# A change to a kernel

A Trainium2 kernel in raw Bass. Each change is traced through the code before it is run; then its result is given, and at the end why.

## The inputs

From the reference program:

~~~python
D_MODEL = 1024
BATCH = 1
SEQ = 1024
DEPTH = 1
D_MIX = D_MODEL
HEAD_DIM = 128
GM_HEADS = 4
GM_WIDTH = GM_HEADS * HEAD_DIM
GM_CHUNK = 128
DN_HEADS = 4
DN_DK = 128
DN_DV = 128
DN_KEY = DN_HEADS * DN_DK
DN_VAL = DN_HEADS * DN_DV
DN_CHUNK = 64
CONV_W = 4
D_IN = 2 * GM_WIDTH + 2 * DN_KEY + 2 * DN_VAL + 2 * DN_HEADS
N_EXPERTS = 32
TOP_K = 4
D_FF = D_MODEL
SWIGLU_LIMIT = 7.0
SWIGLU_ALPHA = 1.702
MOE_BLOCK = 128
EPS = 1e-6
kernel_name = "hymba_gmlp_gdn_moe_layer"
_drawn_inputs = setup_inputs
def setup_inputs(seed: int = 0) -> dict:
    key = jax.random.key(seed)
    ks = jax.random.split(key, 20)
    f32 = jnp.float32
    nrm = lambda k, shape, scale: jax.random.normal(k, shape, f32) * scale
    gain = lambda k, shape: 1.0 + 0.02 * jax.random.normal(k, shape, f32)
    dt = jnp.exp(jax.random.uniform(ks[8], (DEPTH, DN_HEADS), f32, np.log(1e-3), np.log(1e-1)))
    return {
        "x": nrm(ks[0], (BATCH, SEQ, D_MODEL), 1.0),
        "norm_mix_g": gain(ks[1], (DEPTH, D_MODEL)),
        "w_in": nrm(ks[2], (DEPTH, D_MODEL, D_IN), D_MODEL ** -0.5),
        "gm_norm_g": gain(ks[3], (DEPTH, GM_HEADS, HEAD_DIM)),
        "gm_ws": nrm(ks[4], (DEPTH, GM_HEADS, GM_CHUNK, GM_CHUNK), GM_CHUNK ** -0.5),
        "gm_bs": gain(ks[5], (DEPTH, GM_HEADS, GM_CHUNK)),
        "dn_conv_w": nrm(ks[6], (DEPTH, CONV_W, 3 * DN_KEY), CONV_W ** -0.5),
        "dn_a_log": jnp.log(jax.random.uniform(ks[7], (DEPTH, DN_HEADS), f32, 1.0, 16.0)),
        "dn_dt_bias": dt + jnp.log(-jnp.expm1(-dt)),
        "dn_norm_g": gain(ks[9], (DEPTH, DN_DV)),
        "w_out": nrm(ks[10], (DEPTH, D_MIX, D_MODEL), D_MIX ** -0.5),
        "norm_ffn_g": gain(ks[11], (DEPTH, D_MODEL)),
        "router_w": nrm(ks[12], (DEPTH, D_MODEL, N_EXPERTS), D_MODEL ** -0.5),
        "router_b": nrm(ks[13], (DEPTH, N_EXPERTS), 0.01),
        "exp_w_gu": nrm(ks[14], (DEPTH, N_EXPERTS, D_MODEL, 2 * D_FF), D_MODEL ** -0.5),
        "exp_b_gu": nrm(ks[15], (DEPTH, N_EXPERTS, 2 * D_FF), 0.01),
        "exp_w_down": nrm(ks[16], (DEPTH, N_EXPERTS, D_FF, D_MODEL), D_FF ** -0.5),
        "exp_b_down": nrm(ks[17], (DEPTH, N_EXPERTS, D_MODEL), 0.01),
        "final_norm_g": gain(ks[18], (D_MODEL,)),
    }
def setup_inputs(seed=0):
    import zlib
    import numpy as np
    out = dict(_drawn_inputs(seed))
    spreads = {}
    factors = {'gm_norm_g': 2.924, 'exp_b_gu': 8.0, 'exp_b_down': 8.0, 'final_norm_g': 2.9}
    for name, (base, spread) in spreads.items():
        noise = np.random.default_rng([zlib.crc32(name.encode()), seed]).standard_normal(out[name].shape)
        drawn = base * np.exp(spread * noise) if base else spread * noise
        out[name] = __import__('jax').numpy.asarray(drawn.astype(out[name].dtype))
    for name, factor in factors.items():
        out[name] = (out[name] * factor).astype(out[name].dtype)
    return out
~~~

## The kernel

This version passes the check below. Parts that the changes do not touch are left out, as marked.

~~~python
import concourse.bass as bass
from concourse import mybir
from contextlib import ExitStack, contextmanager
D, SEQ, P = 1024, 1024, 128
KT, TT = D // P, SEQ // P
H, W = 4, 512
NE, TOPK, F = 32, 4, 1024
CONV = 4
EPS = 1e-6
LIMIT, ALPHA = 7.0, 1.702
CAP = 256
WIDTHS = (224, 204, 196, 184, 176, 168, 164, 160, 156, 152, 148, 144, 140, 136, 132) + (128,) * 17
TILES = tuple(-(-w // P) for w in WIDTHS)
WIDE = sum(n == 2 for n in TILES)
assert len(WIDTHS) == NE and max(WIDTHS) <= CAP and all(n == 2 for n in TILES[:WIDE])
NMORE = SEQ * TOPK // CAP + NE
STRIDE = SEQ + CAP
U0, V0, Q0, Z0, A0 = 0, W, 2 * W, 5 * W, 6 * W
LROWS = NE * STRIDE
HROWS = SEQ + CAP
T_ANY, T_MAIN, T_MORE = 0, 1, 1 + NE
# ... lines 22 to 26 left out
C_BLK = C_WIDTH + NE
C_HALF, C_EPS = C_BLK + NMORE, C_BLK + NMORE + 1
C_PART = C_EPS + 1
NCST = C_PART + 1
def program(nc, x, norm_mix_g, w_in, gm_norm_g, gm_ws, gm_bs, dn_conv_w, dn_a_log, dn_dt_bias,
# ... lines 32 to 35 left out
    ds = bass.ds
    ctx = ExitStack()
    with ctx:
# ... lines 39 to 41 left out
        def S(name, slot=None):
            key = name if slot is None else f"{name}_{slot}"
            if key not in sems:
                sems[key] = nc.alloc_semaphore(name=key)
            return sems[key]
        cst = sb("cst", [P, NCST])
        ident, tri, ones = cst[:, 0:128], cst[:, 128:256], cst[:, 256:384]
        m0t = cst[:, C_M0T:C_M0T + 128]
        iota_e, width_r = cst[:, C_IOTA:C_IOTA + NE], cst[:, C_WIDTH:C_WIDTH + NE]
        iota_b = cst[:, C_BLK:C_BLK + NMORE]
        def level(l):
            return cst[:, C_LV + 128 * l:C_LV + 128 * (l + 1)]
# ... lines 54 to 62 left out
        NV = CONV * 12 + KT + H + KT
        vT = sb("vT", [P, NV])
        conv_T, mixg_T, bs_T, ffng_T = vT[:, 0:48], vT[:, 48:56], vT[:, 56:60], vT[:, 60:68]
# ... lines 66 to 68 left out
        wsT = sb("wsT", [P, H, P])
# ... lines 70 to 81 left out
        arena = sb("arena", [P, AW])
        used = [0]
        def cut(cols, at=None):
            a = used[0] if at is None else at
            if at is None:
                used[0] += cols
            assert a + cols <= AW, (a, cols)
            return arena[:, a:a + cols]
        def r3(ap, n):
            return ap.rearrange("p (a b) -> p a b", a=n)
        wout = r3(cut(8192), KT)
        mix0 = used[0]
        gm = r3(cut(4096), TT)
        zs = r3(cut(4096), TT)
        big0 = used[0]
        wuvz = r3(cut(KT * 1544), KT)
        qkvT = r3(cut(KT * 1536, big0), 12)
        work0 = used[0]
        yT = r3(cut(8192), KT)
        wq = [r3(cut(2048), KT) for _ in range(2)]
        tmp0 = used[0]
        xn = [cut(1024) for _ in range(2)]
        gv, vsq, vn, gu, gt = [cut(512) for _ in range(5)]
        mixer_end = used[0]
        xr = cut(8192, 0).rearrange("p (t c) -> p t c", t=TT)
        vec_raw = cut(128, mix0 + 5120)
        bgu_raw = r3(cut(512, mix0 + 5248), 4)
        bd_raw = r3(cut(256, mix0 + 5760), 2)
# ... lines 110 to 116 stand in the diff
        mixT = [r3(cut(1024), KT) for _ in range(2)]
        xh = [cut(1024) for _ in range(2)]
        egl = [small[:, 0:4], small[:, 4:8]]
        oss = [small[:, 8:12], small[:, 12:16]]
# ... lines 121 to 134 left out
        wslot = [r3(cut(4096), KT) for _ in range(6)]
# ... lines 136 to 139 left out
        xin = r3(cut(2048), 2)
        xT = r3(cut(2048), KT)
        hT = r3(cut(2048), KT)
        yv = r3(cut(2048), KT)
        yt = r3(cut(2048), 2)
# ... lines 145 to 151 left out
        def bank(n):
            return ps[:, n, :]
# ... lines 154 to 161 left out
        w_in_v = w_in[0].rearrange("(k p) n -> p k n", p=P)
        gu_v = exp_w_gu[0].rearrange("e (k p) (g n) -> e p k g n", p=P, g=2)
        dn_v = exp_w_down[0].rearrange("e (k p) n -> e p k n", p=P)
        def mean_eps(cell, n):
            return nc.vector.tensor_scalar(cell, cell, 1.0 / n, EPS, ALU.mult, ALU.add)
        def rsqrt(cell):
            return nc.gpsimd.tensor_tensor(cell, cell, cst[:, C_HALF:C_HALF + 1].broadcast_to([P, cell.shape[1]]), ALU.pow)
# ... lines 169 to 171 left out
        def _(sp):
            def load_x(t):
                sp.dma_start(xr[:, t, :], x[0, t * P:(t + 1) * P, :]).then_inc(S("x_in", t), 16)
            sp.dma_start(cst[:, 0:C_LV], consts[:, 0:C_LV]).then_inc(S("ident_in"), 16)
# ... lines 176 to 181 left out
            sp.dma_start(cst[:, C_IOTA:NCST], consts[:, C_IOTA:NCST]).then_inc(S("cst_in"), 16)
            for hf in range(2):
                sp.dma_start(wuvz[:, 4 * hf:4 * hf + 4, 0:384], w_in_v[:, 4 * hf:4 * hf + 4, V0:V0 + 384]).then_inc(S("wv_in", hf), 16)
            sp.dma_start(wuvz[:, :, 384:512], w_in_v[:, :, V0 + 384:V0 + W]).then_inc(S("wu_in"), 16)
            sp.dma_start(wuvz[:, :, 512:768], w_in_v[:, :, U0:U0 + 256]).then_inc(S("wu_in"), 16)
# ... lines 187 to 192 left out
            sp.dma_start(wuvz[:, :, 768:1024], w_in_v[:, :, U0 + 256:U0 + W]).then_inc(S("wz_in"), 16)
            sp.dma_start(wuvz[:, :, 1024:1152], w_in_v[:, :, Z0:Z0 + 128]).then_inc(S("wz_in"), 16)
            sp.dma_start(wuvz[:, :, 1152:1544], w_in_v[:, :, Z0 + 128:Z0 + W + 2 * H]).then_inc(S("wab_in"), 16)
# ... lines 196 to 198 left out
            sp.dma_start(cst[:, C_LV:C_IOTA], consts[:, C_LV:C_IOTA]).then_inc(S("levels_in"), 16)
# ... lines 200 to 202 left out
            sp.dma_start(dtb[:], dn_dt_bias[0].partition_broadcast(P)).then_inc(p, 16)
            sp.dma_start(rb[:], router_b[0].partition_broadcast(P)).then_inc(p, 16)
            sp.dma_start(fin_g[:], final_norm_g.partition_broadcast(P)).then_inc(p, 16)
            sp.dma_start(ids_f[:].rearrange("p t j c -> p (t j c)"), tok_rows).then_inc(p, 16)
# ... lines 207 to 216 stand in the diff
            pool.wait_ge(S("cst_in"), 16)
            def x_root(t):
                cell = small[:, 20 + t % 4:21 + t % 4]
                pool.wait_ge(S("x_var"), t + 1)
                rsqrt(cell).then_inc(S("x_rs"), 1)
            x_root(0)
            pool.wait_ge(S("gmg_in"), 16)
            for t in range(TT):
                if t + 1 < TT:
                    x_root(t + 1)
                pool.wait_ge(S("v_var"), t + 1)
                rsqrt(small[:, 16:20]).then_inc(S("v_rs"), 1)
                pool.wait_ge(S("v_rs"), t + 1)
                v.tensor_tensor(heads(vsq), heads(gv), over_cols(small[:, 16:20]), ALU.mult).then_inc(S("vn_a"), 1)
# ... lines 231 to 249 stand in the diff
            pool.wait_ge(S("state_zero"), 1)
        @block.scalar
        def _(act):
            a = nc.scalar
            def x_square(t):
# ... lines 255 to 257 left out
                a.activation(xn[t % 2], xr[:, t, :], ACT.Square, accum_out=small[:, 20 + t % 4:21 + t % 4]).then_inc(S("x_ss"), 1)
            x_square(0)
            for t in range(TT):
# ... lines 261 to 264 left out
                a.activation(gv, flat[:, 2 * 512 + 128:3 * 512 + 128], ACT.Gelu).then_inc(S("gv"), 1)
                act.wait_ge(S("gv"), t + 1)
                a.activation(vsq, gv, ACT.Square).then_inc(S("vsq"), 1)
                act.wait_ge(S("u_proj"), t + 1)
                act.wait_ge(S("gu_free"), t + 1)
                a.activation(gu.rearrange("p (a b) -> p a b", a=2), ps[:, 3:5, 128:384], ACT.Gelu).then_inc(S("gu"), 1)
                act.wait_ge(S("z_proj"), t + 1)
                a.activation(zs[:, t, :], flat[:, 4 * 512 + 384:5 * 512 + 384], ACT.Silu).then_inc(S("z_silu"), 1)
            def decay_exps():
                act.wait_ge(S("ga_y"), 1)
                a.activation(bx_all[:], g_all[:], ACT.Abs)
                a.activation(small[:, 24:28], alog[:], ACT.Exp)
                act.drain()
                a.activation(bx_all[:], bx_all[:], ACT.Exp, scale=-1.0)
                a.activation(be_all[:], ab[:, :, H:2 * H], ACT.Exp, scale=-1.0)
                act.drain()
                a.activation(bx_all[:], bx_all[:], ACT.Ln, bias=1.0)
# ... lines 282 to 320 stand in the diff
            pe.wait_ge(S("ident_in"), 16)
            pe.wait_ge(S("ps_zero"), 1)
            pe.wait_ge(S("vec_in"), 16 * 4)
            t_.transpose(ps[:, 3, 0:NV], vec_raw[0:NV, :], ident[0:NV, 0:NV]).then_inc(S("vec_T"), 1)
            def parameters():
                pe.wait_ge(S("par_in"), 16 * 3)
                for q in range(2):
                    t_.transpose(ps[:, 4, q * P:(q + 1) * P], bd_raw[:, q, :], ident)
                for q in range(4):
                    t_.transpose(ps[:, 5, q * P:(q + 1) * P], bgu_raw[:, q, :], ident)
                for h in range(H):
                    last = t_.transpose(ps[:, 6, h * P:(h + 1) * P], ws_raw[:, h, :], ident)
                last.then_inc(S("par_T"), 1)
            def x_columns(t):
                pe.wait_ge(S("xn"), t + 1)
                for hf in range(2):
                    q = 2 * t + hf
                    if q >= 3:
                        pe.wait_ge(S("xT_free"), q - 2)
# ... lines 340 to 345 stand in the diff
                for n, (bk, to, c0, width) in enumerate(PIECES):
                    if t == 0 and n == 1:
                        pe.wait_ge(S("vec_done"), 1)
                        pe.wait_ge(S("wu_in"), 32)
# ... lines 350 to 354 left out
                    if t:
                        if n < 2:
                            pe.wait_ge(S("gv"), t)
                        if n == 1 or n == 2:
                            pe.wait_ge(S("gu"), t)
                        if n >= 2:
                            pe.wait_ge(S("z_silu"), t)
                        if n == 3:
                            pe.wait_ge(S("ab_sb"), t)
                    for k in range(KT):
                        if n == 0 and k % 4 == 0:
                            pe.wait_ge(S("wv_in", k // 4), 16)
                        last = t_.matmul(bank(bk)[:, to:to + width], yT[:, k, t * P:(t + 1) * P], wuvz[:, k, c0:c0 + width],
                                         start=(k == 0), stop=(k == KT - 1))
                    last.then_inc(S(("v_half", "v_proj", "u_proj", "z_proj")[n]), 1)
                    if n == 1 and t + 1 < TT:
# ... lines 371 to 407 stand in the diff
            v.memset(ps[:], 0.0).then_inc(S("ps_zero"), 1)
            dve.wait_ge(S("vec_T"), 1)
            v.tensor_copy(vT[:], ps[:, 3, 0:NV])
            dve.drain()
            for n in ("gv_free", "gu_free", "gt_free", "vn_free", "vec_done"):
                dve.sem_inc(S(n), 1)
            def parameters():
# ... lines 415 to 417 left out
                v.tensor_tensor(wsT[:], heads(bank(6)), over_heads(tri), ALU.mult)
                dve.drain()
                dve.sem_inc(S("par_done"), 1)
            def x_scale(t):
                cell = small[:, 20 + t % 4:21 + t % 4]
                dve.wait_ge(S("x_ss"), t + 1)
                mean_eps(cell, D).then_inc(S("x_var"), 1)
                dve.wait_ge(S("x_rs"), t + 1)
                v.tensor_scalar(xn[t % 2], xr[:, t, :], cell, None, ALU.mult).then_inc(S("xn"), 1)
            def x_out(t):
                for hf in range(2):
                    q = 2 * t + hf
# ... lines 430 to 435 stand in the diff
                if t + 1 < TT:
                    x_scale(t + 1)
# ... lines 438 to 443 stand in the diff
                mean_eps(small[:, 16:20], P).then_inc(S("v_var"), 1)
                dve.wait_ge(S("z_silu"), t + 1)
                v.tensor_copy(ab[:, t, :], bank(5)[:, 384:392]).then_inc(S("ab_sb"), 1)
                dve.wait_ge(S("gate_ps"), t + 1)
                v.tensor_tensor(heads(gt), heads(bank(6)), over_cols(bs_T), ALU.add)
                dve.drain()
                dve.wait_ge(S("gu"), t + 1)
                v.tensor_tensor(gm[:, t, :], gt, gu, ALU.mult).then_inc(S("gate_done"), 1)
# ... lines 452 to 461 stand in the diff
                v.tensor_tensor(g_all[:], ab[:, :, 0:H], dtb[:].unsqueeze(1).broadcast_to([P, TT, H]), ALU.add)
                dve.drain()
                dve.sem_inc(S("ga_y"), 1)
                dve.wait_ge(S("ga_exp"), 1)
                v.tensor_scalar(g_all[:], g_all[:], 0.0, None, ALU.max)
                v.tensor_scalar(be_all[:], be_all[:], 1.0, None, ALU.add)
                v.tensor_scalar(small[:, 24:28], small[:, 24:28], -1.0, None, ALU.mult)
                dve.drain()
                v.tensor_tensor(g_all[:], g_all[:], bx_all[:], ALU.add)
# ... lines 471 to 503 stand in the diff
            dve.wait_ge(S("gates_done"), 1)
        projections.close()
        nc.clear_and_free_semaphores(list(sems.values()))
# ... lines 507 to 511 left out
        def cols(c):
            return slice(c * P, (c + 1) * P)
        def h_cols(c):
            return qkvT[:, 0:KT, cols(c)]
        @block.sync
        def _(sp):
# ... lines 518 to 523 left out
            sp.dma_start(h_dram[SEQ:HROWS, :], pad_zeros).then_inc(S("list_pad"), 16)
            sp.dma_start(h2_dram[SEQ:HROWS, :], pad_zeros).then_inc(S("list_pad"), 16)
# ... lines 526 to 545 left out
        def _(pool):
            v = nc.gpsimd
            def start(i):
                for s in (range(2) if i == 0 else (1, 0)):
# ... lines 550 to 553 left out
                    v.tensor_tensor(heads(QD[s]), heads(QD[s]), qkvT[:, 0:4, cols(c)], ALU.mult).then_inc(S("QD", s), 1)
            def first_u(i):
                for s in range(2):
# ... lines 557 to 559 left out
                    v.tensor_tensor(heads(Um[s]), over_heads(ident), heads(Um[s]), ALU.subtract).then_inc(S("U0", s), 1)
# ... lines 561 to 607 left out
        def _(act):
            a = nc.scalar
            def start(i):
                for s in (range(2) if i == 0 else (1, 0)):
# ... lines 612 to 615 left out
                    a.activation(egl[s], heads(bank(b0))[:, :, P - 1], ACT.Exp).then_inc(S("egl", s), 1)
                    a.activation(QD[s], bank(b0), ACT.Exp).then_inc(S("EB", s), 1)
                    act.wait_ge(S("dD", s), i + 1)
                    a.activation(EV[s], EV[s], ACT.Exp).then_inc(S("E_exp", s), 1)
# ... lines 620 to 624 left out
            def hT_copy(i, s, banks=(1, 5)):
                act.wait_ge(S("hT_ps", s), i + 1)
                for half, bk in enumerate(banks):
                    last = a.activation(h_cols(2 * i + s)[:, 4 * half:4 * half + 4, :], heads(bank(bk)), ACT.Copy)
                last.then_inc(S("hT_sb", s), 1)
            def logits(i, s):
                act.wait_ge(S("lg_ps", s), i + 1)
                act.wait_ge(S("h_rs", s), i + 1)
                a.activation(lg[s], bank(4 * s + 1)[:, 0:NE], ACT.Copy, scale=small[:, 28 + s:29 + s]).then_inc(S("lg_sb", s), 1)
# ... lines 634 to 637 left out
            def gate_exp(i, s):
                act.wait_ge(S("rel", s), i + 1)
                a.activation(gx[s][:, 0:TOPK], gx[s][:, 0:TOPK], ACT.Exp, accum_out=gx[s][:, TOPK:TOPK + 1]).then_inc(S("rel_exp", s), 1)
            def finish(i):
# ... lines 642 to 644 left out
                for s in range(2):
                    act.wait_ge(S("vt", s), i + 1)
                    for h in range(H):
                        last = a.activation(vb[s][:, h * P:(h + 1) * P], bank(4 * s + 3)[:, h * P:(h + 1) * P], ACT.Copy,
                                            scale=be_all[:, 2 * i + s, h:h + 1])
                    last.then_inc(S("vb", s), 1)
                for s in range(2):
                    act.wait_ge(S("kt", s), i + 1)
                    for h in range(H):
                        last = a.activation(kbg[s][:, h * P:(h + 1) * P], bank(4 * s)[:, h * P:(h + 1) * P], ACT.Copy,
                                            scale=bx_all[:, 2 * i + s, h:h + 1])
                    last.then_inc(S("kbg", s), 1)
                for l in range(2, LEVELS):
                    for s in range(2):
                        act.wait_ge(S("TU", s), 5 * i + l - 1)
                        a.activation(Um[s], bank(4 * s), ACT.Copy).then_inc(S("Uc", s), 1)
# ... lines 661 to 667 left out
                for s in range(2):
                    act.wait_ge(S("wT", s), i + 1)
                    a.activation(nW[s], bank(4 * s + 3), ACT.Copy, scale=-1.0).then_inc(S("nwT", s), 1)
                for s in range(2):
                    act.wait_ge(S("vnew", s), i + 1)
                    a.activation(EV[s], bank(4 * s), ACT.Copy).then_inc(S("vn_sb", s), 1)
# ... lines 674 to 693 left out
        def _(pe):
            t_ = nc.tensor
# ... lines 696 to 722 left out
            def ranks(i, s):
                pe.wait_ge(S("mask", s), i + 1)
                t_.matmul(bank(4 * s)[:, 0:NE], tri, msk[s], start=True, stop=True)
                t_.matmul(bank(4 * s)[:, NE:2 * NE], ones, msk[s], start=True, stop=True).then_inc(S("rank_ps", s), 1)
# ... lines 727 to 887 left out
            t_.matmul(bank(7)[:, 0:NE], ones[0:NE, :], by_rank, start=True, stop=True).then_inc(S("order_ps"), 1)
        @block.vector
        def _(dve):
# ... lines 891 to 907 left out
            def chunk(i):
                for s in range(2):
# ... lines 910 to 914 left out
                    v.tensor_tensor(heads(Tm[s]), heads(Tm[s]), over_heads(ident), ALU.add).then_inc(S("Tl", s), 1)
# ... lines 916 to 918 left out
                for l in range(1, LEVELS):
# ... lines 920 to 922 left out
                    for s in range(2):
# ... lines 924 to 928 left out
                        if l < LEVELS - 1:
                            dve.wait_ge(S("TP", s), 5 * i + l)
                            v.tensor_tensor(Tm[s], Tm[s], bank(b0 + 3), ALU.subtract).then_inc(S("Tl", s), 1)
                        else:
                            dve.wait_ge(S("PU", s), i + 1)
                            v.tensor_tensor(Um[s], Um[s], bank(b0), ALU.subtract).then_inc(S("Ul", s), 1)
# ... lines 935 to 968 left out
            def best_four(i, s):
# ... lines 970 to 974 left out
                v.tensor_scalar(gx[s][:, 0:TOPK], best[s][:, 0:TOPK], best[s][:, 0:1], None, ALU.subtract).then_inc(S("rel", s), 1)
# ... lines 976 to 982 left out
                v.tensor_reduce(msk[s], oh[s].rearrange("p j e -> p e j"), AX.X, ALU.add).then_inc(S("mask", s), 1)
            def rows_of(i, s):
# ... lines 985 to 1001 left out
                dve.sem_inc(S("dest", s), 1)
# ... lines 1003 to 1051 left out
        def each_more(eng, first, last):
            left = eng.value_load(tab[0:1, T_ANY:T_ANY + 1], min_val=0, max_val=CAP)
# ... lines 1054 to 1060 left out
        LAST = NE - 1
# ... lines 1062 to 1125 left out
        def _(pool):
            v = nc.gpsimd
            def gather(to, lrow, b, tiles):
# ... lines 1129 to 1131 left out
                pool.sem_inc(S("gathering"), 1)
                for j in range(tiles):
                    pool.indirect_dma_start(xin[:, j, :], None, h2_dram,
                                            bass.IndirectOffsetOnAxis(ap=to[:, j, 0:1], axis=0)).then_inc(S("xin", j), 16)
# ... lines 1136 to 1138 left out
            def scatter(rows, b, n):
                pool.wait_ge(S("yt"), b + 1)
                pool.sem_inc(S("scattering"), 1)
                for j in range(-(-n // P)):
                    p = min(P, n - j * P)
                    pool.indirect_dma_start(h_dram, bass.IndirectOffsetOnAxis(ap=rows[0:p, j, 0:1], axis=0),
                                            yt[0:p, j, :], None, compute_op=ALU.add).then_inc(S("y_out"), 16)
# ... lines 1146 to 1186 left out
            pool.indirect_dma_start(out[0], bass.IndirectOffsetOnAxis(ap=last_rows[:, 0, 0:1], axis=0), yt[:, 0, :], None,
                                    bounds_check=SEQ - 1, oob_is_err=False).then_inc(S("last_out"), 16)
# ... lines 1189 to 1196 left out
            def all_again():
                pool.sem_inc(S("exp_end"), 1)
                for q in range(2):
                    tile_roots(q, 1)
            with each_more(pool, last_sums, all_again) as i:
# ... lines 1202 to 1206 left out
                pool.sem_inc(S("more_stored"), 1)
        @block.scalar
        def _(act):
            a = nc.scalar
            def sigmoid(b, n, between=lambda m: None):
                for m in range(8):
                    act.wait_ge(S("gmn", m % 2), 4 * b + m // 2 + 1)
                    a.activation(sg[m % 2][:, 0:n], gmn[m % 2][:, 0:n], ACT.Sigmoid, scale=ALPHA).then_inc(S("sg", m % 2), 1)
# ... lines 1215 to 1223 left out
            def evict(wide, n, bias):
                for d in range(8):
                    act.wait_ge(S("down", d % 2), 4 * wide + d // 2 + 1)
                    if d % 4 == 3:
                        act.sem_inc(S("w_used", 4 + d // 4), 1)
                    if d == 7:
                        act.sem_inc(S("hT_free"), 1)
                    a.activation(yv[:, d, 0:n], bank(6 + d % 2)[:, 0:n], ACT.Identity, bias=bias[:, 16 + d:17 + d]
                                 ).then_inc(S("yv"), 1)
            for r in range(NE):
# ... lines 1234 to 1238 left out
                else:
                    for q in range(2):
                        act.wait_ge(S("yt_ps", q), tiles_to(r + 1))
                        act.sem_inc(S("w_used", 4 + q), 1)
                        if r == LAST:
                            act.wait_ge(S("last_h"), q + 1)
                            half = slice(512 * q, 512 * (q + 1))
                            a.activation(hj[:, half], yt[:, 1, half], ACT.Square, accum_out=small[:, 40 + q:41 + q]
                                         ).then_inc(S("l_ss"), 1)
                    act.sem_inc(S("hT_free"), 1)
            act.wait_ge(S("more_ready"), 1)
            def all_again():
                act.sem_inc(S("exp_end"), 1)
# ... lines 1252 to 1258 left out
        def _(pe):
            t_ = nc.tensor
            for g in range(6):
                pe.sem_inc(S("w_used", g), 1)
            pe.sem_inc(S("hT_free"), 1)
# ... lines 1264 to 1335 left out
            with each_more(pe, lambda: None, lambda: pe.sem_inc(S("exp_end"), 1)) as i:
# ... lines 1337 to 1344 left out
        def _(dve):
# ... lines 1346 to 1349 left out
            for m in range(4):
                dve.sem_inc(S("gu_bank", m), 1)
            for r in range(2):
                dve.sem_inc(S("tr_bank", r), 1)
            dve.sem_inc(S("banks_free"), 1)
            def plan_more():
# ... lines 1356 to 1414 left out
                dve.sem_inc(S("more_ready"), 1)
            def rows_in(before, tiles):
# ... lines 1417 to 1421 left out
                dve.sem_inc(S("xin_free"), 1)
            def rows_out(j, before, of):
                for r in range(2):
                    dve.wait_ge(S("yt_ps", r), before + (j + 1))
                    v.tensor_scalar(yt[:, j, 512 * r:512 * (r + 1)], bank(6 + r), of[:, j, 1:2], None, ALU.mult).then_inc(S("tr_bank", r), 1)
# ... lines 1427 to 1430 left out
            def clamps(b, n, of, between):
                for m in range(8):
                    r = m % 2
                    dve.wait_ge(S("gu_ps", m % 4), 2 * b + m // 4 + 1)
                    if m % 2 == 1:
                        dve.sem_inc(S("w_used", m // 2), 1)
                    if m >= 2:
                        dve.wait_ge(S("hT"), 8 * b + m - 1)
                    v.tensor_scalar(gmn[r][:, 0:n], bank(m % 4)[:, 0:n], of[:, m:m + 1], LIMIT, ALU.add, ALU.min).then_inc(S("gmn", r), 1)
# ... lines 1440 to 1447 left out
            def rows_out_narrow(r):
                dve.wait_ge(S("y_out"), 16 * tiles_to(r))
                dve.wait_ge(S("bd_in", r % 2), 16 * ((r - WIDE) // 2 + 1))
                for q in range(2):
                    half = yt[:, 0, 512 * q:512 * (q + 1)]
# ... lines 1453 to 1495 left out
            gate = rec[LAST % 3][:, 0, 1:2]
            def last_half(q):
                half = slice(512 * q, 512 * (q + 1))
# ... lines 1499 to 1586 left out
~~~

## The check

Each version is built for the chip and then run in the instruction-level simulator with its race detector on. The run must end, and the outputs must be finite and agree with the reference within bounds. A version can fail by a data race, a semaphore race, a deadlock, NaN or inf, wrong values, a read of memory that it has not written, or a refusal by the build. The simulator fills memory that was never written with NaN and refuses most reads of bytes that still belong to an earlier tile.

## Change 1, to the kernel above

~~~diff
--- before.py
+++ after.py
@@ -110,7 +110,14 @@
         ws_raw = r3(cut(512, mix0 + 6016), H)
         cb = [cut(CONV - 1 + SEQ, tmp0 + 1028 * s) for s in range(2)]
         cacc = [cut(1024, tmp0 + 2056 + 1024 * s) for s in range(2)]
-        usq = cut(8192, 0).rearrange("p (u c) -> p u c", u=2 * KT)
+        HALF, KH = SEQ // 2, KT // 2
+        tB = [r3(cut(2048, 2048 * n), KH) for n in range(3)]
+        usq = [r3(cut(1024, 6144 + 1024 * s), 2) for s in range(2)]
+        sA = [r3(cut(512, big0 + 1024 * 11), KH), r3(cut(512, big0 + 1024 * 11 + 512), KH), r3(cut(512, big0 + 1024 * 10 + 512), KH)]
+        def w_part(u, k, s):
+            return wq[u % 2][:, KH * k:KH * (k + 1), P * s:P * (s + 1)]
+        def y_part(k, half):
+            return yT[:, KH * k:KH * (k + 1), HALF * half:HALF * (half + 1)]
         used[0] = work0
         Pm, nW, EV, QD, LT, AT, Tm, Um, kbg, ke, vb = [[cut(512) for _ in range(2)] for _ in range(11)]
         Sm = cut(512)
@@ -207,10 +214,9 @@
             sp.dma_start(rw[:], router_w[0].rearrange("(k p) e -> p k e", p=P)).then_inc(p, 16)
             for u in range(2):
                 sp.dma_start(wq[u], w_in_v[:, :, Q0 + 256 * u:Q0 + 256 * (u + 1)]).then_inc(S("wq_in", u), 16)
-            with sp.Fori(1, 3) as i:
-                for s in range(2):
-                    sp.wait_ge(S("wq_used", s), i)
-                    sp.dma_start(wq[s], w_in_v[:, :, ds(512 * i + (256 * s + Q0), 256)]).then_inc(S("wq_in", s), 16)
+            for u in range(2, 6):
+                sp.wait_ge(S("prod"), 7 * (u - 1))
+                sp.dma_start(wq[u % 2], w_in_v[:, :, Q0 + 256 * u:Q0 + 256 * (u + 1)]).then_inc(S("wq_in", u % 2), 16)
         @block.gpsimd
         def _(pool):
             v = nc.gpsimd
@@ -231,19 +237,43 @@
                 pool.wait_ge(S("vn_a"), t + 1)
                 pool.wait_ge(S("vn_free"), t + 1)
                 v.tensor_tensor(vn, vsq, gmg[:], ALU.mult).then_inc(S("vn"), 1)
+            def weight_sums(u):
+                a11, a12, a21, a22 = w_part(u, 0, 0), w_part(u, 1, 0), w_part(u, 0, 1), w_part(u, 1, 1)
+                pool.wait_ge(S("wq_in", u % 2), 16 * (u // 2) + 16)
+                if u:
+                    pool.wait_ge(S("prod"), 7 * u - 2)
+                v.tensor_tensor(sA[0], a21, a22, ALU.add).then_inc(S("sum"), 1)
+                pool.wait_ge(S("sum"), 4 * u + 1)
+                v.tensor_tensor(sA[1], sA[0], a11, ALU.subtract).then_inc(S("sum"), 1)
+                v.tensor_tensor(a21, a11, a21, ALU.subtract).then_inc(S("sum"), 1)
+                pool.wait_ge(S("sum"), 4 * u + 2)
+                if u:
+                    pool.wait_ge(S("prod"), 7 * u)
+                v.tensor_tensor(sA[2], a12, sA[1], ALU.subtract).then_inc(S("sum"), 1)
+            def squares(c):
+                s, u = c % 2, c // 2
+                if u:
+                    pool.wait_ge(S("unit", s), u)
+                for hf in range(2):
+                    pool.wait_ge(S("silu", s), u + 1 if s else 2 * u + hf + 1)
+                    cell = qkvT[:, c, 512 * hf:512 * (hf + 1)]
+                    v.tensor_tensor(usq[s][:, hf, :], cell, cell, ALU.mult).then_inc(S("usq", s), 1)
+            pool.wait_ge(S("z_proj"), TT)
+            pool.wait_ge(S("xn"), TT)
+            weight_sums(0)
             pool.wait_ge(S("late_in"), 16 * 7)
             pool.wait_ge(S("vec_done"), 1)
             v.tensor_tensor(rw[:], rw[:], over_cols(ffng_T, NE), ALU.mult).then_inc(S("rw_gain"), 1)
             pool.wait_ge(S("z_silu"), 8)
             v.tensor_tensor(zs.rearrange("p t (h c) -> p (t h) c", h=H), zs.rearrange("p t (h c) -> p (t h) c", h=H),
                             over_heads(dng[:], TT * H), ALU.mult).then_inc(S("z_gain"), 1)
-            pool.wait_ge(S("xn"), TT)
-            for c in range(KT):
-                pool.wait_ge(S("silu", c % 2), c // 2 + 1)
-                for hf in range(2):
-                    cell = qkvT[:, c, 512 * hf:512 * (hf + 1)]
-                    v.tensor_tensor(usq[:, 2 * c + hf, :], cell, cell, ALU.mult).then_inc(S("usq"), 1)
-            pool.wait_ge(S("silu", 0), 6)
+            for u in range(6):
+                if u + 1 < 6:
+                    weight_sums(u + 1)
+                if u < 4:
+                    squares(2 * u + 1)
+                    squares(2 * u)
+            pool.wait_ge(S("silu", 0), 12)
             pool.wait_ge(S("silu", 1), 6)
             v.memset(Sm, 0.0).then_inc(S("state_zero"), 1)
             pool.wait_ge(S("z_gain"), 1)
@@ -282,39 +312,44 @@
                 act.drain()
                 act.sem_inc(S("ga_exp"), 1)
             def norm_roots(c):
+                s, u = c % 2, c // 2
                 for hf in range(2):
-                    act.wait_ge(S("uss", c % 2), c - c % 2 + hf + 1)
-                    a.activation(usq[:, 2 * c + hf, :], bank(4 + 2 * (c % 2) + hf), ACT.Ln, bias=cst[:, C_EPS:C_EPS + 1]
-                                 ).then_inc(S("uss_log", c % 2), 1)
+                    act.wait_ge(S("uss", hf), 2 * u + 1 + (1 - s))
+                    a.activation(usq[s][:, hf, :], bank(6 + hf), ACT.Ln, bias=cst[:, C_EPS:C_EPS + 1]
+                                 ).then_inc(S("uss_log", hf), 1)
                 act.drain()
                 for hf in range(2):
-                    a.activation(usq[:, 2 * c + hf, :], usq[:, 2 * c + hf, :], ACT.Exp, scale=-0.5).then_inc(S("urs"), 1)
+                    last = a.activation(usq[s][:, hf, :], usq[s][:, hf, :], ACT.Exp, scale=-0.5)
+                last.then_inc(S("urs", s), 1)
+            def silu_half(u, hf):
+                act.wait_ge(S("cacc", 0), 2 * u + hf + 1)
+                half = slice(512 * hf, 512 * (hf + 1))
+                a.activation(qkvT[:, 2 * u, half], cacc[0][:, half], ACT.Silu).then_inc(S("silu", 0), 1)
+            def silu_second(u):
+                act.wait_ge(S("cacc", 1), u + 1)
+                a.activation(qkvT[:, 2 * u + 1, :], cacc[1], ACT.Silu).then_inc(S("silu", 1), 1)
             act.wait_ge(S("gate_done"), 8)
-            act.wait_ge(S("pad_zero"), 1)
-            for c in range(12):
-                s = c % 2
-                for hf in range(2):
-                    act.wait_ge(S(f"qkv_proj{hf}", s), c // 2 + 1)
-                    a.activation(cb[s][:, CONV - 1 + 512 * hf:CONV - 1 + 512 * (hf + 1)], bank(2 * s + hf), ACT.Copy
-                                 ).then_inc(S("cb", s), 1)
-                if s:
-                    act.sem_inc(S("wq_used", c // 2 % 2), 1)
-                if 1 <= c <= KT:
-                    norm_roots(c - 1)
-                if c == 11:
-                    for hf in range(2):
-                        act.wait_ge(S("cacc", s), c // 2 + hf + 1)
-                        last = a.activation(qkvT[:, c, 512 * hf:512 * (hf + 1)], cacc[s][:, 512 * hf:512 * (hf + 1)], ACT.Silu)
-                    last.then_inc(S("silu", s), 1)
+            for u in range(6):
+                if u:
+                    silu_second(u - 1)
+                act.wait_ge(S("prod"), 7 * u + 1)
+                a.activation(cb[1][:, CONV - 1:CONV - 1 + 512], bank(7 * u % 6), ACT.Copy).then_inc(S("p1_sb"), 1)
+                if u == 0:
+                    decay_exps()
                 else:
-                    act.wait_ge(S("cacc", s), c // 2 + 1)
-                    a.activation(qkvT[:, c, :], cacc[s], ACT.Silu).then_inc(S("silu", s), 1)
-                if c == 0:
-                    decay_exps()
-                if c == 10:
+                    silu_half(u - 1, 1)
+                if 1 <= u <= 4:
+                    norm_roots(2 * u - 1)
+                silu_half(u, 0)
+                if 1 <= u <= 4:
+                    norm_roots(2 * u - 2)
+                if u == 5:
                     act.wait_ge(S("gc_ready"), 1)
                     a.activation(sub_all[:], g_all[:], ACT.Exp)
                     a.activation(bx_all[:], gc_all[:], ACT.Exp).then_inc(S("ga_egc"), 1)
+            act.wait_ge(S("sum"), 24)
+            silu_second(5)
+            silu_half(5, 1)
         @block.tensor
         def _(pe):
             t_ = nc.tensor
@@ -340,6 +375,13 @@
                     for k in range(4):
                         last = t_.transpose(bank((0, 1, 7)[q % 3])[:, k * P:(k + 1) * P], xn[t % 2][:, (4 * hf + k) * P:(4 * hf + k + 1) * P], ident)
                     last.then_inc(S("xT"), 1)
+            def gate(t):
+                pe.wait_ge(S("vn"), t + 1)
+                pe.wait_ge(S("gt_free"), t + 1)
+                for h in range(H):
+                    last = t_.matmul(bank(6)[:, h * P:(h + 1) * P], wsT[:, h, :], vn[:, h * P:(h + 1) * P],
+                                     start=True, stop=True)
+                last.then_inc(S("gate_ps"), 1)
             x_columns(0)
             for t in range(TT):
                 pe.wait_ge(S("xT_free"), 2 * t + 2)
@@ -371,37 +413,61 @@
                         x_columns(t + 1)
                     if t == 0 and n == 0:
                         parameters()
-                pe.wait_ge(S("vn"), t + 1)
-                pe.wait_ge(S("gt_free"), t + 1)
-                for h in range(H):
-                    last = t_.matmul(bank(6)[:, h * P:(h + 1) * P], wsT[:, h, :], vn[:, h * P:(h + 1) * P],
-                                     start=True, stop=True)
-                last.then_inc(S("gate_ps"), 1)
-            pe.wait_ge(S("gu"), TT)
-            pe.wait_ge(S("z_silu"), TT)
-            pe.wait_ge(S("ab_sb"), TT)
-            for c in range(12):
-                s, w = c % 2, c // 2 % 2
-                if s == 0:
-                    pe.wait_ge(S("wq_in", w), 16 * (c // 4) + 16)
-                if c >= 2:
-                    pe.wait_ge(S("cb", s), c - s)
+                if t + 1 < TT:
+                    gate(t)
+            def product(u, p, left, right):
+                to = bank((7 * u + p) % 6)
+                for k in range(KH):
+                    last = t_.matmul(to, left[:, k, :], right[:, k, :], start=(k == 0), stop=(k == KH - 1))
+                last.then_inc(S("prod"), 1)
+                return last
+            def square_sums(c):
+                s, u = c % 2, c // 2
                 for hf in range(2):
-                    for k in range(KT):
-                        last = t_.matmul(bank(2 * s + hf), wq[w][:, k, s * P:(s + 1) * P],
-                                         yT[:, k, 512 * hf:512 * (hf + 1)], start=(k == 0), stop=(k == KT - 1))
-                    last.then_inc(S(f"qkv_proj{hf}", s), 1)
-                if 1 <= c <= KT:
-                    n, o = c - 1, (c - 1) % 2
-                    pe.wait_ge(S("usq"), 2 * n + 2)
-                    if n >= 2:
-                        pe.wait_ge(S("uss_log", o), n - o)
-                    for hf in range(2):
-                        t_.matmul(bank(4 + 2 * o + hf), ones, usq[:, 2 * n + hf, :], start=True, stop=True).then_inc(S("uss", o), 1)
-                if c == KT + 1:
+                    pe.wait_ge(S("usq", s), 2 * u + hf + 1)
+                    if c != 1:
+                        pe.wait_ge(S("uss_log", hf), 2 * u + (1 - s))
+                    t_.matmul(bank(6 + hf), ones, usq[s][:, hf, :], start=True, stop=True).then_inc(S("uss", hf), 1)
+            for u in range(6):
+                pe.wait_ge(S("wq_in", u % 2), 16 * (u // 2) + 16)
+                if u:
+                    pe.wait_ge(S("p_add"), 7 * u - 6)
+                product(u, 0, w_part(u, 0, 0), y_part(0, 0))
+                if u:
+                    pe.wait_ge(S("p_add"), 7 * u - 5)
+                product(u, 1, w_part(u, 1, 0), y_part(1, 0))
+                if u == 0:
+                    gate(TT - 1)
+                    pe.wait_ge(S("gv"), TT)
+                    pe.wait_ge(S("gu"), TT)
+                    pe.wait_ge(S("z_silu"), TT)
+                    pe.wait_ge(S("ab_sb"), TT)
+                    pe.wait_ge(S("t_sums"), 4)
+                else:
+                    pe.wait_ge(S("p_add"), 7 * u - 4)
+                if 1 <= u <= 4:
+                    square_sums(2 * u - 1)
+                if u == 5:
                     pe.wait_ge(S("g_ready"), 1)
-                    pe.wait_ge(S("uss_log", 1), KT)
+                    pe.wait_ge(S("uss_log", 0), 8)
                     t_.matmul(bank(6)[:, 0:TT * H], tri, g_all[:].rearrange("p t h -> p (t h)"), start=True, stop=True).then_inc(S("gc_ps"), 1)
+                pe.wait_ge(S("sum"), 4 * u + 2)
+                product(u, 2, sA[1], tB[1])
+                if u:
+                    pe.wait_ge(S("p_add"), 7 * u - 1)
+                else:
+                    pe.wait_ge(S("t_sums"), 5)
+                pe.wait_ge(S("sum"), 4 * u + 3)
+                product(u, 3, w_part(u, 0, 1), y_part(0, 1))
+                if 1 <= u <= 4:
+                    square_sums(2 * u - 2)
+                product(u, 4, sA[0], tB[0])
+                if u:
+                    pe.wait_ge(S("p_add"), 7 * u)
+                product(u, 5, w_part(u, 1, 1), tB[2])
+                pe.wait_ge(S("sum"), 4 * u + 4)
+                pe.wait_ge(S("p1_sb"), u + 1)
+                product(u, 6, sA[2], y_part(1, 1))
         @block.vector
         def _(dve):
             v = nc.vector
@@ -430,6 +496,15 @@
                     dve.wait_ge(S("xT"), q + 1)
                     v.tensor_tensor(yT[:, 4 * hf:4 * hf + 4, t * P:(t + 1) * P], heads(bank((0, 1, 7)[q % 3])),
                                     over_cols(mixg_T[:, 4 * hf:4 * hf + 4]), ALU.mult).then_inc(S("xT_free"), 1)
+            def column_sums(t):
+                at = slice((t - TT // 2) * P, (t - TT // 2 + 1) * P)
+                b11, b12, b21, b22 = y_part(0, 0)[:, :, at], y_part(0, 1)[:, :, at], y_part(1, 0)[:, :, at], y_part(1, 1)[:, :, at]
+                dve.drain()
+                v.tensor_tensor(tB[0][:, :, at], b12, b11, ALU.subtract)
+                dve.drain()
+                v.tensor_tensor(tB[1][:, :, at], b22, tB[0][:, :, at], ALU.subtract)
+                dve.drain()
+                v.tensor_tensor(tB[2][:, :, at], tB[1][:, :, at], b21, ALU.subtract).then_inc(S("t_sums"), 1)
             x_scale(0)
             x_out(0)
             for t in range(TT):
@@ -438,6 +513,8 @@
                     x_out(t + 1)
                 if t == 0:
                     parameters()
+                if t >= TT // 2:
+                    column_sums(t)
                 dve.wait_ge(S("vsq"), t + 1)
                 v.tensor_reduce(small[:, 16:20], heads(vsq), AX.X, ALU.add)
                 dve.drain()
@@ -452,10 +529,11 @@
                 dve.drain()
                 for n in ("gv_free", "gu_free", "gt_free", "vn_free"):
                     dve.sem_inc(S(n), 1)
+            dve.wait_ge(S("z_proj"), TT)
+            v.tensor_tensor(y_part(0, 1), y_part(1, 1), y_part(0, 1), ALU.subtract).then_inc(S("t_sums"), 1)
             for s in range(2):
                 v.memset(cb[s][:, 0:CONV - 1], 0.0)
             dve.drain()
-            dve.sem_inc(S("pad_zero"), 1)
             def decays():
                 dve.wait_ge(S("levels_in"), 16)
                 dve.wait_ge(S("late_in"), 16 * 7)
@@ -471,33 +549,57 @@
                 v.reciprocal(be_all[:], be_all[:])
                 dve.drain()
                 v.tensor_tensor(g_all[:], g_all[:], small[:, 24:28].unsqueeze(1).broadcast_to([P, TT, H]), ALU.mult).then_inc(S("g_ready"), 1)
-            def conv(c):
+            def conv(c, to, n):
                 s = c % 2
-                if c >= 2:
-                    dve.wait_ge(S("silu", s), c // 2)
-                for to, n in ((0, SEQ),) if c < 11 else ((0, 512), (512, 512)):
-                    dve.wait_ge(S("cb", s), c - s + (1 if to + n < SEQ else 2))
-                    acc = cacc[s][:, to:to + n]
-                    v.tensor_scalar(acc, cb[s][:, to:to + n], conv_T[:, c:c + 1], None, ALU.mult)
-                    for j in range(1, CONV):
-                        dve.drain()
-                        last = v.scalar_tensor_tensor(acc, cb[s][:, to + j:to + j + n], conv_T[:, 12 * j + c:12 * j + c + 1],
-                                                      acc, ALU.mult, ALU.add)
-                    last.then_inc(S("cacc", s), 1)
+                dve.drain()
+                acc = cacc[s][:, to:to + n]
+                v.tensor_scalar(acc, cb[s][:, to:to + n], conv_T[:, c:c + 1], None, ALU.mult)
+                for j in range(1, CONV):
+                    dve.drain()
+                    last = v.scalar_tensor_tensor(acc, cb[s][:, to + j:to + j + n], conv_T[:, 12 * j + c:12 * j + c + 1],
+                                                  acc, ALU.mult, ALU.add)
+                last.then_inc(S("cacc", s), 1)
             def normalise(c):
+                s, u = c % 2, c // 2
+                dve.wait_ge(S("urs", s), u + 1)
                 for hf in range(2):
-                    dve.wait_ge(S("urs"), 2 * c + hf + 1)
                     cell = qkvT[:, c, 512 * hf:512 * (hf + 1)]
-                    v.scalar_tensor_tensor(cell, cell, P ** -0.5 if c < H else 1.0, usq[:, 2 * c + hf, :], ALU.mult, ALU.mult)
-            for c in range(12):
-                conv(c)
-                if c == 0:
+                    last = v.scalar_tensor_tensor(cell, cell, P ** -0.5 if c < H else 1.0, usq[s][:, hf, :], ALU.mult, ALU.mult)
+                last.then_inc(S("unit", s), 1)
+            lo, hi = slice(CONV - 1, CONV - 1 + 512), slice(CONV - 1 + 512, CONV - 1 + 1024)
+            def combine(u, p, to, of, op=ALU.add):
+                dve.wait_ge(S("prod"), 7 * u + p + 1)
+                v.tensor_tensor(to, of, bank((7 * u + p) % 6), op).then_inc(S("p_add"), 1)
+            for u in range(6):
+                first, second = cb[0], cb[1]
+                dve.wait_ge(S("p1_sb"), u + 1)
+                combine(u, 1, first[:, lo], second[:, lo])
+                if u == 0:
                     decays()
-                if 1 <= c <= KT:
-                    normalise(c - 1)
-                if c == 10:
+                else:
+                    dve.wait_ge(S("silu", 0), 2 * u - 1)
+                conv(2 * u, 0, 512)
+                combine(u, 2, first[:, hi], second[:, lo])
+                dve.drain()
+                combine(u, 3, second[:, hi], first[:, hi])
+                if 1 <= u <= 4:
+                    normalise(2 * u - 1)
+                if u == 5:
                     dve.wait_ge(S("gc_ps"), 1)
                     v.tensor_copy(gc_all[:].rearrange("p t h -> p (t h)"), bank(6)[:, 0:TT * H]).then_inc(S("gc_ready"), 1)
+                dve.drain()
+                combine(u, 4, first[:, hi], first[:, hi])
+                combine(u, 5, second[:, lo], second[:, hi], ALU.subtract)
+                combine(u, 4, second[:, hi], second[:, hi])
+                if u:
+                    dve.wait_ge(S("silu", 1), u)
+                conv(2 * u + 1, 0, SEQ)
+                combine(u, 6, first[:, hi], first[:, hi])
+                if u:
+                    dve.wait_ge(S("silu", 0), 2 * u)
+                conv(2 * u, 512, 512)
+                if 1 <= u <= 4:
+                    normalise(2 * u - 2)
             dve.wait_ge(S("ga_egc"), 1)
             v.scalar_tensor_tensor(sub_all[:], sub_all[:], -1.0, be_all[:], ALU.mult, ALU.mult)
             v.tensor_tensor(bx_all[:], bx_all[:], be_all[:], ALU.mult).then_inc(S("gates_done"), 1)
~~~

### Trace

1. The diff, hunk by hunk.
   - Layout: `usq` shrinks to two 1024-column slots at 6144. `tB[0..2]` take arena 0..6144. `sA[0..2]` lie at big0+11264, +11776 and +10752. `w_part` and `y_part` are views.
   - SP: `wq` reloads wait on `prod`, not `wq_used`.
   - Pool: `weight_sums` (`sum`) and `squares` (`usq_s`, `unit_s`).
   - ACT: only product 0 is copied out (`p1_sb`). The even chunks' Silu comes in halves, and `norm_roots` uses banks 6 and 7.
   - PE: `gate(7)` is delayed, seven products per `u` go to bank (7u+p)%6, and `square_sums` is new.
   - DVE: `column_sums` (`t_sums`), `y_part(0,1)` overwritten, `combine` (`p_add`), new conv order. `pad_zero` is gone.

2. Algebra. Pool makes S1=a21+a22, S2=S1-a11, S3=a11-a21 (in place over a21) and S4=a12-S2. DVE makes T1=b12-b11, T2=b22-T1, T4=T2-b21 and T3=b22-b12. The products are a11b11, a12b21, S2T2, S3T3, S1T1, a22T4 and S4b22.
   `combine` gives first.lo=P0+P1, first.hi=P0+P2, second.hi=that+P3 and first.hi+=P4. Then second.lo=second.hi-P5, second.hi+=P4 and first.hi+=P6. Those are the four Winograd quadrants. The subtract is `of` minus bank, the required sign. Shapes: left [128,128], right [128,512], four k steps each, one bank of output.

3. Does `column_sums` overwrite x that is still needed? At t=4 it writes columns 0..127 of every 512 block in 0..6144, touching xr tiles 0..5. `x_scale(5)` ran earlier in that iteration, after `x_ss`≥5+1, so ACT's read of tile 5 was over, and `dve.drain()` precedes the first write. Tiles 6 and 7 start at 6144, outside `tB`. yT for token tile 4 came from `x_out(4)` one iteration earlier. At t=7, `x_out(7)` was in iteration 6. Closed. `usq` takes 6144..8192 only after Pool's `xn`≥8.

4. T3 overwrites `y_part(0,1)`. The preceding `dve.wait_ge(S("z_proj"), TT)` puts it after every projection read of yT. PE products 0 and 1 read other quarters. Product 3 waits `t_sums`≥5; product 2 waits ≥4. The in-place operand names the same elements, so each is read before it is written.

5. `sA` lies inside `wuvz` (12352 columns from big0). `pool.wait_ge(S("z_proj"), TT)` comes first. For u=1, `prod`≥5 means product 4 of u=0 has read sA[0], and also product 2 has read sA[1]. `prod`≥7 before S4 covers sA[2]. For u=5 the values are 33 and 35. S2 waits `sum`≥4u+1 for S1, and S4 waits ≥4u+2, as the Trainium skill's GPSIMD engine reference wants a semaphore where another core's bytes are read; here the partitions also match. S3 overwrites a21 only after S1 has completed.

6. `wq` reload: u=2 waits `prod`≥7, u=5 waits ≥28, each being all products of u-2. Product 6 waited `sum`≥4u+4, so Pool's reads are over too. The next increment on `wq_in` therefore follows both consumers' waits on the old value; no wait can be met by a mix.

7. PSUM banks. Product n reuses bank n%6 of product n-6. For u=1, p0 uses bank 1, formerly (0,1), wait `p_add`≥1. For p1, (0,2), ≥2. For p2, (0,3), ≥3. For p3, (0,4), which is read twice, at adds four and six: wait 7-1=6. For p4, (0,5) is add five, covered. For p5, (0,6), ≥7. For p6, (1,0), `p1_sb`≥2. At u=5 the same formulas give 29, 30, 31, 34, 35. For u=0, banks 0 and 1 were freed by `xT_free`≥16. Banks 2..5 are freed by `gv`, `gu`, `z_silu` and `ab_sb`, all waited before product 2. No bank conflict.

8. cb and cacc. Removing `pad_zero` leaves the pads written and read by DVE, with a drain between. ACT's copy into cb[1].lo for u follows `silu_second(u-1)`, which waits `cacc_1`≥u, so conv's reads are over. cacc[0] first half: `silu_0`≥2u-1; u=1 gives 1, which is `silu_half(0,0)`. Second half: ≥2u. cacc[1]: `silu_1`≥u. On DVE, combine 2 to combine 3 has a drain, as do combine 3 to combine 4/5 and combine 4 to combine 6 (inside conv). Combine 1 of the next u rewrites cb[0][512:515], while the last conv step reads 515..1026, so not even those meet. cacc over `vn`: `gate_ps`≥8 was waited by DVE.

9. Norm chain, order c=1,0,3,2,5,4,7,6. `uss` per half counts 1,2,3,...,8. `norm_roots` waits 2u+1+(1-s): 1,2,3,4, final 8. PE waits `uss_log` at c=0:1, c=3:2, c=2:3, c=6:7. `usq[s]` is rewritten by `squares` after `unit`≥u. The gc matmul into bank 6 waits `uss_log_0`≥8. Every count matches.

10. Is there a cycle? Pool's first pass needs `prod`≥5 and ≥7, all in u=0, none of which needs squares. Then `squares(1)` needs `silu_second(0)`, and `squares(0)` needs `silu_half(0,1)`, which ACT reaches after product (1,0). PE's `square_sums(1)` then proceeds, and ACT roots 1. DVE `normalise(1)` sits after `conv(2,0,512)`, which is what ACT's `silu_half(1,0)` needs. PE's `square_sums(0)` follows product 3, needing only u=0 adds and `sum`≥7. Pool's next `prod`≥12 comes after it. The middle trips repeat this shift. At u=5 gc needs `g_ready` and root 6, both earlier. `gate(7)` depends on nothing behind the first two products. No cycle.

11. Tail: `silu_half(5,0)` writes qkvT[10][0:512], clear of sA[2] at column 512 of it. `silu_second(5)` has `sum`≥24 and `cacc_1`≥6, after add five of u=5, so products 0..5 are done and sA[0], sA[1] free. `silu_half(5,1)` follows combine 6, freeing sA[2]. The `Sm` memset over wq[1] waits `silu_0`≥12 and `silu_1`≥6.

12. Operands: Pool touches only SBUF, each DVE add has one PSUM input, and ACT copies PSUM to fp32 SBUF. Float32 Winograd adds a few roundings, small beside ordinary bounds, though a near tie in the top four could shift.

13. No fault was found. The riskiest new access is the second read of product 4's bank, closed by `pe.wait_ge(S("p_add"), 7 * u - 1)`; next is `tB` over xr, closed by the `x_ss` wait and drain. The forecast is a pass, with rounding at the router as the residual risk.

Verdict before the run: it passes the check (chance of passing: 87 in 100).

### Result

The version passed the check.

## Why change 1 passed

A near version failed with a data race:

~~~text
RaceCondition: Single-core race (core 0)
WRITE(arena) without proper synchronization with prior op READ(arena) which is PE instruction #376, but this WRITE is only synchronized with PE instructions through #371. The current op is SDMA packets on HWDGE queue of SP (qSPDynamicHW) engines 0,1,2,3,4,5,6,7,8,9,10,11,12,13,14,15 (#35 on engine 0).
Prior Instruction I-1013 :  PE Matmult wait:S[sum]>=3 out=[dt.float32@ps_set+1536:[[4096, 128], [1, 512]]] in=[dt.float32@arena_set+29248:[[45632, 128], [1, 512]], dt.float32@arena_set+37056:[[45632, 128], [1, 128]]] start_tensor_calc=True stop_tensor_calc=False tile_size=(128, 128) tile_position=(0, 0) 
[cut]
~~~

From that version to this one:

~~~diff
--- before.py
+++ after.py
@@ -114,5 +114,5 @@
         tB = [r3(cut(2048, 2048 * n), KH) for n in range(3)]
         usq = [r3(cut(1024, 6144 + 1024 * s), 2) for s in range(2)]
-        sA = [r3(cut(512, big0 + 1024 * 11), KH), r3(cut(512, big0 + 1024 * 11 + 512), KH), r3(cut(512, big0 + 1024 * 10), KH)]
+        sA = [r3(cut(512, big0 + 1024 * 11), KH), r3(cut(512, big0 + 1024 * 11 + 512), KH), r3(cut(512, big0 + 1024 * 10 + 512), KH)]
         def w_part(u, k, s):
             return wq[u % 2][:, KH * k:KH * (k + 1), P * s:P * (s + 1)]
@@ -215,8 +215,7 @@
             for u in range(2):
                 sp.dma_start(wq[u], w_in_v[:, :, Q0 + 256 * u:Q0 + 256 * (u + 1)]).then_inc(S("wq_in", u), 16)
-            with sp.Fori(1, 3) as i:
-                for s in range(2):
-                    sp.wait_ge(S("wq_used", s), i)
-                    sp.dma_start(wq[s], w_in_v[:, :, ds(512 * i + (256 * s + Q0), 256)]).then_inc(S("wq_in", s), 16)
+            for u in range(2, 6):
+                sp.wait_ge(S("prod"), 7 * (u - 1))
+                sp.dma_start(wq[u % 2], w_in_v[:, :, Q0 + 256 * u:Q0 + 256 * (u + 1)]).then_inc(S("wq_in", u % 2), 16)
         @block.gpsimd
         def _(pool):
@@ -349,4 +348,5 @@
                     a.activation(sub_all[:], g_all[:], ACT.Exp)
                     a.activation(bx_all[:], gc_all[:], ACT.Exp).then_inc(S("ga_egc"), 1)
+            act.wait_ge(S("sum"), 24)
             silu_second(5)
             silu_half(5, 1)
@@ -469,5 +469,4 @@
                 pe.wait_ge(S("p1_sb"), u + 1)
                 product(u, 6, sA[2], y_part(1, 1))
-                pe.sem_inc(S("wq_used", u % 2), 1)
         @block.vector
         def _(dve):
@@ -589,4 +588,5 @@
                     dve.wait_ge(S("gc_ps"), 1)
                     v.tensor_copy(gc_all[:].rearrange("p t h -> p (t h)"), bank(6)[:, 0:TT * H]).then_inc(S("gc_ready"), 1)
+                dve.drain()
                 combine(u, 4, first[:, hi], first[:, hi])
                 combine(u, 5, second[:, lo], second[:, hi], ALU.subtract)
~~~

The weak spot is reloading a `wq` slot while queued matmuls still read it. In this version SP waits `sp.wait_ge(S("prod"), 7 * (u - 1))`, and `prod` rises through `last.then_inc(S("prod"), 1)` on the last matmul of each product. For `u` = 2 the value 7 means that all seven products of `u` = 0 are complete, among them the four that read `wq[0]` (0, 1, 3 and 5).

The near version instead waited on `wq_used`, raised by `pe.sem_inc(S("wq_used", u % 2), 1)` after product 6. The rule is the Trainium skill's, on its PSUM page: a sequencer instruction's increment waits only for dispatch of earlier matmuls, while an increment attached to the matmul fires on completion.

The message fits. The named matmul waits `sum` >= 3, writes offset 1536 (bank 3), and reads arena 29248, the start of `y_part(0, 1)`, and arena 37056, which is `wq[0]` at 36928 plus 128, or `w_part(0, 0, 1)`. That is the first matmul of product 3 for `u` = 0. The racing write is SP's DMA, likely the reload for `u` = 2, since the message does not name its address. It was ordered with PE only through #371, short of #376.

The trace in hindsight. The forecast was right. Step 6 decided it: `prod` >= 7 for `u` = 2 and >= 28 for `u` = 5 cover every product on the slot being refilled. It counted the values correctly but did not say that the increments sit on the matmuls, which is what separates the two versions on this fault; the diff also moves `sA[2]`, adds a wait on `sum` and adds a drain, none of which orders SP's reload behind the matmuls. Step 13 ranked product 4's bank and `tB` as riskier than this.

The counts in steps 5, 7, 9 and 10 recompute as written.

The result settles, for the simulator, the doubt in step 12 about rounding and a near tie in the top four; that step rested on a guess about the bounds. It shows nothing about the chip, where the version was not run.

To carry over. To check when a DMA refills a buffer that matmuls read: the semaphore it waits on should be incremented by the last reading matmul itself or a later one, or by an instruction that comes behind a wait on such an increment or behind a drain of PE, and not by a bare `sem_inc` on the same engine's sequencer after it with no such wait or drain between.
